# A change to a kernel

A Trainium2 kernel in raw Bass. Each change is traced through the code before it is run; then its result is given, and at the end why.

## The inputs

From the reference program:

~~~python
D_MODEL = 1024
BATCH = 1
SEQ = 512
DEPTH = 1
DEC_BATCH = 8
DEC_SEQ = 8
PAST_LEN = 2048
PAGE_SIZE = 128
HEAD_DIM = 64
D_ATTN = D_MODEL // 2
N_HEADS = D_ATTN // HEAD_DIM
N_KV_HEADS = N_HEADS // 4
GQA_GROUP = N_HEADS // N_KV_HEADS
KV_DIM = N_KV_HEADS * HEAD_DIM
N_BRANCH = 3
CMP_LEN = 32
CMP_STRIDE = 16
CMP_HIDDEN = HEAD_DIM
SEL_BLOCK = 64
N_SEL = 16
WINDOW = 512
ROT_DIM = HEAD_DIM // 4
ROPE_THETA = 500000.0
D_CONV = D_MODEL - D_ATTN
CONV_W = 3
D_MIX = D_ATTN + D_CONV
D_FF = ((8 * D_MODEL + 3 * 256 - 1) // (3 * 256)) * 256
N_IN = D_ATTN + 2 * N_BRANCH * KV_DIM + N_BRANCH * N_HEADS + 3 * D_CONV
Q_BLOCK = 64
EPS = 1e-6
NEG_INF = -1e30
SEL_BONUS = 1e3
kernel_name = 'hymba_nsa_shortconv_adaln_step'
~~~

The reference program's inputs, by name, type and shape:

~~~text
x_prompt: float32 [1, 512, 1024]
x_sample: float32 [8, 8, 1024]
cache_k_cmp: float32 [1, 160, 128, 2, 64]
cache_v_cmp: float32 [1, 160, 128, 2, 64]
cache_k_slc: float32 [1, 160, 128, 2, 64]
cache_v_slc: float32 [1, 160, 128, 2, 64]
state_k_win: float32 [1, 8, 512, 2, 64]
state_v_win: float32 [1, 8, 512, 2, 64]
state_conv: float32 [1, 8, 2, 512]
page_table: int32 [8, 16]
c_prompt: float32 [1, 1024]
c_sample: float32 [8, 1024]
w_ada: float32 [1, 1024, 6144]
b_ada: float32 [1, 6144]
ln1_g: float32 [1, 1024]
w_in: float32 [1, 1024, 2840]
q_norm_g: float32 [1, 64]
k_norm_g: float32 [1, 3, 64]
pe_cmp: float32 [1, 32, 64]
w_ck1: float32 [1, 2048, 64]
w_ck2: float32 [1, 64, 64]
w_cv1: float32 [1, 2048, 64]
w_cv2: float32 [1, 64, 64]
w_conv: float32 [1, 3, 512]
attn_out_g: float32 [1, 512]
conv_out_g: float32 [1, 512]
w_o: float32 [1, 1024, 1024]
ln2_g: float32 [1, 1024]
w_gu: float32 [1, 1024, 5632]
w_down: float32 [1, 2816, 1024]
~~~

## The kernel

This version passes the check below. Parts that the changes do not touch are left out, as marked.

~~~python
from contextlib import ExitStack
import concourse.bass as bass
import numpy as np
from concourse import mybir
ALU = mybir.AluOpType
ACT = mybir.ActivationFunctionType
AX = mybir.AxisListType.X
F32 = mybir.dt.float32
F32R = mybir.dt.float32r
I32 = mybir.dt.int32
U32 = mybir.dt.uint32
D = 1024
SEQ, NB, NQ = 512, 8, 8
TS = NB * NQ
TOK = SEQ + TS
HALF = TOK // 2
HD, NH, NKV, G = 64, 8, 2, 4
KV = NKV * HD
PAST = 2048
CH = PAST // 16
NC = CH - 1
PCH = SEQ // 16
PNC = PCH - 1
NF = 2816
NFT = NF // 128
# ... lines 26 to 29 left out
QS = HD ** -0.5
WR = 4
CR = 4
TM = [128, 128, 128, 128, TS]
TQ, TKC, TVC, TKS, TVS, TKW, TVW, TG, TEND = 0, 512, 640, 768, 896, 1024, 1152, 1280, 1304
C_ID, C_ROPE, C_ROPEC, C_CAUS, C_CMB, C_CM01, C_NEW, C_WIN, C_OVL, C_TRI, C_SEL, C_ONE, C_P8, C_END = np.cumsum(
# ... lines 36 to 39 left out
ADA_STEPS = 10
# ... lines 41 to 59 left out
    for gp in range(4):
# ... lines 61 to 73 left out
def plan_banks():
    ring, wide, low_ring, extra = [], [], [], []
# ... lines 76 to 86 left out
    for u in range(19):
        if u < 17:
            ring += [("xt", u + 1, i) for i in range(4)]
        if u < 18:
# ... lines 91 to 108 stand in the diff
        low_ring += [("pcS", t, 0), ("pcS", t, 1), ("pcPT", t, 0), ("pcPT", t, 1)]
        wide.append(("pO", t, 0))
        for br in range(2):
            wide.append(("pO", t, 1 + br))
# ... lines 113 to 118 left out
    before = len(ring)
# ... lines 120 to 150 left out
def decoder_kernel(nc, a, o):
# ... lines 152 to 154 left out
    with ExitStack() as ctx:
# ... lines 156 to 162 left out
        def sem(name):
            return ctx.enter_context(nc.semaphore(name))
        bank = [ctx.enter_context(nc.psum_tensor(f"bank{i}", [128, 512], F32)) for i in range(8)]
        bank_filled = [sem(f"bank_filled{i}") for i in range(8)]
        bank_free = [sem(f"bank_free{i}") for i in range(8)]
        cst = sb("cst", C_END)
# ... lines 169 to 171 left out
        kTc = hbuf[:, 0:2048].rearrange("p (b s n) -> p b s n", b=2, s=2)
        pT = hbuf[:, 2048:4096].rearrange("p (s n) -> p s n", s=16)
# ... lines 174 to 186 left out
        late = arena[:, CR * 2048:NFT * TOK]
        hcT = late[:, 0:4 * TOK].rearrange("p (f n) -> p f n", f=4)
        yrs = late[:, 4 * TOK:5 * TOK]
        modss = late[0:9, 0:2048]
# ... lines 191 to 199 stand in the diff
        osm = late[0:TS, 0:1536].rearrange("p (h c n) -> p h c n", h=8, c=3)
        otmp = late[:, 1536:2048]
        ulr = late[0:18, 3800:4312]
# ... lines 203 to 208 stand in the diff
        mem = sb("mem", 4 * TOK + 2048 + 7168)
        vTt = mem[:, 0:4 * TOK]
# ... lines 211 to 214 left out
        qTp = att[:, 0:2048].rearrange("p (g n) -> p g n", g=4)
        gbc = att[:, 5120:7168].rearrange("p (s n) -> p s n", s=2)
        qblk = att[:, 2048:2560]
        kTp = att[:, 2560:3584].rearrange("p (x n) -> p x n", x=2)
        kTn = att[:, 3584:3712].rearrange("p (x n) -> p x n", x=2)
        kcm = att[:, 3712:4864].rearrange("p (b n) -> p b n", b=9)
# ... lines 221 to 226 left out
        wnd = winb.rearrange("p (x b n) -> p x b n", x=2, b=2)
# ... lines 228 to 235 left out
        gat = sb("gat", 120)
        gate = gat[:, :].rearrange("p (t h c) -> p t h c", t=5, h=8)
        small = sb("small", 256)
        selb = sb("selb", 512)
# ... lines 240 to 261 left out
        consts_loaded, gains_loaded, c_loaded, comp_w_loaded, bias_loaded, conv_state_loaded, pages_loaded = (
            sem(n) for n in ("consts_loaded", "gains_loaded", "c_loaded", "comp_w_loaded", "bias_loaded",
                             "conv_state_loaded", "pages_loaded"))
# ... lines 265 to 272 stand in the diff
         c_exp, c_prob, c_group, sel_ready, s_min, s_exp, o_row, p_in, p_exp, p_prob, p_soft, attn_ready, a_square,
         a_root, a_ready, x1_ready, x1_square, x1_root, x1n_ready, dn_read, out_ready, hi_ready, lo_ready,
         h_low, h_high, h_low2) = (sem(n) for n in (
# ... lines 276 to 279 left out
        def ps(key):
            return bank[at[key][0]]
        def want_free(eng, key):
            b, n = at[key]
            if n:
                eng.wait_ge(bank_free[b], n)
        def want_filled(eng, key):
            b, n = at[key]
            eng.wait_ge(bank_filled[b], n + 1)
        def want_emptied(eng, key):
            b, n = at[key]
            eng.wait_ge(bank_free[b], n + 1)
        def fills(ins, key):
            ins.then_inc(bank_filled[at[key][0]], 1)
        def frees(ins, key):
            ins.then_inc(bank_free[at[key][0]], 1)
# ... lines 296 to 303 left out
        for gp in range(4):
            caches += [("cache_k_slc", 2 * gp + b, ("T", gp, 3, b)) for b in range(2)]
            caches += [("cache_v_slc", 2 * gp + b, ("O", gp, 0)) for b in range(2)]
        def cache(eng, i):
            eng.wait_ge(cache_loaded[i % CR], 16 * (i // CR + 1))
            return cring[:, i % CR, :].rearrange("p (s n) -> p s n", s=16)
# ... lines 310 to 349 left out
        def _(sp):
            for t in range(5):
                sp.dma_start(xs[0:TM[t], t, :], tok_rows("x_prompt", "x_sample", t)).then_inc(x_loaded[t], 16)
            for dst, c0, w in ((modss[:, 0:2048], 0, 2048), (modss2, 3 * D, 2048),
                               (grow[:, 0:D], 2 * D, D), (grow[:, D:2 * D], 5 * D, D)):
                sp.dma_start(dst, a["b_ada"][0:1, c0:c0 + w].to_broadcast([9, w])).then_inc(bias_loaded, 16)
            def load(i):
# ... lines 357 to 365 left out
                dst, k0, nk, w = wch[:, i % WR], 512 * kh, 4, 512
                if kind == "gu":
                    for x in range(2):
                        c0 = x * NF + 256 * n
# ... lines 370 to 373 left out
                src, c0 = a[{"ada": "w_ada", "in": "w_in", "cv": "w_in", "wo": "w_o", "dn": "w_down"}[kind]], 512 * n
                if kind == "in":
                    w = min(512, TEND - c0)
                if kind == "cv":
                    c0 = TEND + 512 * (0, 2, 1)[n]
# ... lines 379 to 387 left out
            def store(dst, src):
                sp.dma_start(dst, src).then_inc(stored, 16)
# ... lines 390 to 392 left out
            for c0, name in ((TKC, "p_k_cmp"), (TVC, "p_v_cmp")):
                sp.dma_start(out_rows(name), pj[:, 0:4, c0:c0 + 128]).then_inc(kvc_stored, 16)
# ... lines 395 to 406 left out
            sp.wait_ge(nrm_done, 6)
# ... lines 408 to 419 left out
            for gp in range(4):
                sp.wait_ge(o_row, gp + 1)
                sp.dma_start(o_rows[2 * gp:2 * gp + 2].rearrange("b h q n -> (b h q) n"),
                             orows[:, 192 * gp:192 * gp + 192]).then_inc(rows_out, 16)
            sp.wait_ge(rows_out, 64)
            for b in range(NB):
                sp.dma_start(late[NQ * b:NQ * b + NQ, 0:1536].rearrange("q (h n) -> q h n", h=8),
                             o_rows[b].rearrange("h q n -> q h n")).then_inc(rows_back, 16)
            want_filled(sp, ("O", 3, 1))
            for t in range(5):
                sp.dma_start(xin[0:TM[t], t, :], tok_rows("x_prompt", "x_sample", t)).then_inc(xin_loaded, 16)
            for i in range(done + WR, len(chunks)):
                load(i)
            for n in range(2):
                for t in range(5):
                    sp.wait_ge(out_ready, 5 * n + t + 1)
                    dst = o["y_prompt"][0, 128 * t:128 * t + 128, :] if t < 4 else o["y_sample"].rearrange("b q d -> (b q) d")
                    count += store(dst[:, 512 * n:512 * n + 512], xs[0:TM[t], t, 512 * n:512 * n + 512])
            sp.wait_ge(kvc_stored, 32)
            sp.wait_ge(stored, 16 * count)
        @block.gpsimd
        def _(pool):
            for b in range(NB):
                pt = a["page_table"]
# ... lines 444 to 456 stand in the diff
                slot = cring[:, i % CR, :]
                if b is None:
                    pool.wait_ge(kvc_stored, 32)
                    pool.dma_start(slot[0:PCH, :], o[name].rearrange("l b (c s) k d -> (l b c) (s k d)", s=16)
                                   ).then_inc(cache_loaded[i % CR], 16)
# ... lines 462 to 471 stand in the diff
                for k0, n, z, zl in hlo_at[1:]:
                    ins = low(pool, zl[:, :, cols], z[:, :, cols], hhi[:, k0:k0 + n, cols])
                ins.then_inc(h_low2, 1)
        def spread_chunks(copy, u, i, n):
# ... lines 476 to 481 left out
        def _(act):
            steps = [0]
            def link(ins):
                steps[0] += 1
                ins.then_inc(act_step, 1)
                act.wait_ge(act_step, steps[0])
            act.dma_start(cst[:, :], a["consts"]).then_inc(consts_loaded, 16)
# ... lines 489 to 496 left out
            act.dma_start(gains[:, 0:64], a["q_norm_g"].to_broadcast([128, 64])).then_inc(gains_loaded, 16)
# ... lines 498 to 522 left out
            for n in range(3):
# ... lines 524 to 526 left out
                for t in range(5):
                    want_filled(act, ("in", n, t))
                    dst, src = pj[0:TM[t], t, 512 * n:512 * n + w], ps(("in", n, t))[0:TM[t], 0:w]
                    if n == 0:
                        dst = dst.rearrange("p (g k d) -> p g k d", g=4, k=2)
                        src = src.rearrange("p (k g d) -> p g k d", k=2, g=4)
# ... lines 533 to 546 left out
            def nrm(i):
                act.wait_ge(nrm_square, i + 1)
                P, n = NORMS[i][1], NORMS[i][2]
                act.activation(small[0:P, 64:64 + n], small[0:P, 32:32 + n], ACT.Sqrt, bias=epst[0:P, 0:1], scale=1.0 / HD
                               ).then_inc(nrm_root, 1)
# ... lines 552 to 558 left out
            for u in range(18):
# ... lines 560 to 567 left out
                act.copy(half[:, :, 0:m], ps(("pre", u))[64:128, 0:2 * n].rearrange("p (k c) -> p k c", k=2)[:, :, 1:n]
                         ).then_inc(half_ready, 1)
                want_emptied(act, ("pre", u))
                if u:
# ... lines 572 to 579 stand in the diff
                want_filled(act, ("kct", i))
# ... lines 581 to 619 stand in the diff
                for hh in range(2):
                    want_filled(act, ("pcPT", t, hh))
                    frees(act.copy(ppTc[:, 4 * hh:4 * hh + 4, :],
                                   ps(("pcPT", t, hh))[0:PNC, :].rearrange("p (h n) -> p h n", h=4)), ("pcPT", t, hh))
                for br in range(2):
                    for i in range(NH + 1):
                        if i < NH:
                            want_emptied(act, ("pS", t, br, i))
                            w = 128 * (t + 1)
                            c0 = 128 + 8 * br + i
                            act.activation(psb[:, i % 2, 0:w], psb[:, i % 2, 0:w], ACT.Exp, bias=small[:, 144 + i:145 + i],
                                           scale=-1.0, accum_out=small[:, c0:c0 + 1]).then_inc(p_soft, 1)
# ... lines 632 to 707 left out
        def _(dve):
            steps = [0]
            def link(ins):
                steps[0] += 1
                ins.then_inc(dve_step, 1)
                dve.wait_ge(dve_step, steps[0])
# ... lines 714 to 716 left out
            dve.memset(qblk, 0.0).then_inc(cleared, 1)
# ... lines 718 to 722 left out
            def evac(key, dst, src):
                want_filled(dve, key)
                frees(dve.tensor_copy(dst, src), key)
# ... lines 726 to 752 left out
            for n in range(ADA_FIRST):
                ada_rows(n)
                if n == 3:
# ... lines 756 to 763 left out
                    for k in range(8):
                        dve.tensor_scalar(hT[:, k, 0:SEQ], hT[:, k, 0:SEQ], mod[:, 0, 0, k, 0:1], mod[:, 0, 1, k, 0:1],
                                          ALU.mult, ALU.add).then_inc(hT_ready, 1)
# ... lines 767 to 813 left out
            def norm_rope(i):
                name, P, n, t0, nt, nh, gain = NORMS[i]
                if name == "kcm":
                    for b in range(t0, t0 + nt):
                        want_emptied(dve, ("cmp", 2 * b))
                    v = kcm[0:P, t0:t0 + nt, :]
                else:
                    for t in range(t0, t0 + nt):
                        want_emptied(dve, ("in", {"q": 0, "ks": 1, "kw": 2}[name], t))
                    c0 = {"q": TQ, "ks": TKS, "kw": TKW}[name]
                    v = pj[0:P, t0:t0 + nt, c0:c0 + 64 * nh]
                v = v.rearrange("p t (h d) -> p t h d", h=nh)
                q = sqb[0:P, 0:64 * n].rearrange("p (t h d) -> p t h d", t=nt, h=nh)
                link(dve.tensor_tensor(q, v, v, ALU.mult))
                dve.tensor_reduce(small[0:P, 32:32 + n], q, AX, ALU.add).then_inc(nrm_square, 1)
                dve.wait_ge(nrm_root, i + 1)
                link(dve.reciprocal(small[0:P, 32:32 + n], small[0:P, 64:64 + n]))
                rs = small[0:P, 32:32 + n].rearrange("p (t h) -> p t h", t=nt).unsqueeze(3).to_broadcast([P, nt, nh, 64])
                link(dve.tensor_tensor(v, v, rs, ALU.mult))
                gn = gains[0:P, 64 * gain:64 * gain + 64].unsqueeze(1).unsqueeze(1).to_broadcast([P, nt, nh, 64])
                link(dve.tensor_tensor(v, v, gn, ALU.mult))
                if name == "kcm":
                    cs = cst[0:P, C_ROPEC:C_ROPEC + 16].unsqueeze(1).to_broadcast([P, nt, 16])
                else:
                    cs = cst[0:P, C_ROPE + 16 * t0:C_ROPE + 16 * (t0 + nt)].rearrange("p (t c) -> p t c", t=nt)
                cos, sin = (cs[:, :, x:x + 8].unsqueeze(2).to_broadcast([P, nt, nh, 8]) for x in (0, 8))
                x1, x2 = v[:, :, :, 0:8], v[:, :, :, 8:16]
                r = [ropb[0:P, 256 * j:256 * j + 8 * n].rearrange("p (t h d) -> p t h d", t=nt, h=nh) for j in range(4)]
                dve.tensor_tensor(r[0], x1, cos, ALU.mult)
                dve.tensor_tensor(r[1], x2, sin, ALU.mult)
                dve.tensor_tensor(r[2], x2, cos, ALU.mult)
                link(dve.tensor_tensor(r[3], x1, sin, ALU.mult))
                dve.tensor_tensor(x1, r[0], r[1], ALU.subtract)
                dve.tensor_tensor(x2, r[2], r[3], ALU.add).then_inc(nrm_done, 1)
                dve.wait_ge(nrm_done, i + 1)
# ... lines 849 to 858 left out
            for u in range(18):
# ... lines 860 to 868 left out
                frees(dve.tensor_tensor(half[:, :, 0:m], half[:, :, 0:m],
                                        ps(("pre", u))[0:64, 0:2 * n].rearrange("p (k c) -> p k c", k=2)[:, :, 0:m], ALU.add),
# ... lines 871 to 882 stand in the diff
                want_filled(dve, key)
                for k in range(2):
                    r = slice(64 * k, 64 * k + 64)
# ... lines 886 to 906 stand in the diff
                r1, r2 = (z.rearrange("p (j i) -> p j i", j=NC1) for z in (rk1, rk2))
                dve.tensor_tensor(r1, vi, vj, ALU.is_gt)
                link(dve.tensor_tensor(r2, vi, vj, ALU.is_equal))
                link(dve.tensor_tensor(rk2, rk2, cst[:, C_TRI:C_TRI + 900], ALU.mult))
                link(dve.tensor_tensor(rk1, rk1, rk2, ALU.add))
                link(dve.tensor_reduce(sel32[:, 1:31], r1, AX, ALU.add))
# ... lines 913 to 954 stand in the diff
                    key = ("O", gp, x)
# ... lines 956 to 964 left out
            for t in range(4):
# ... lines 966 to 988 left out
                def add_branch(x):
# ... lines 990 to 1003 left out
                    if x == 2:
                        dve.tensor_tensor(ov, ov, ot, ALU.add).then_inc(attn_ready, 1)
# ... lines 1006 to 1022 left out
            dve.wait_ge(rows_back, 128)
            ov = pj[0:TS, 4, 0:512].rearrange("p (h d) -> p h d", h=8)
            ot = otmp[0:TS, :].rearrange("p (h d) -> p h d", h=8)
            for x in range(3):
# ... lines 1027 to 1030 left out
                if x == 2:
                    dve.tensor_tensor(ov, ov, ot, ALU.add).then_inc(attn_ready, 1)
# ... lines 1033 to 1061 left out
            dve.wait_ge(stored, 16 * N_STORED)
            dve.wait_ge(kvc_stored, 32)
            dve.wait_ge(xin_loaded, 80)
            for n in range(2):
                cols = slice(512 * n, 512 * n + 512)
                for t in range(6):
                    if n and t:
                        second_norm(t - 1)
                    if t < 5:
# ... lines 1071 to 1076 left out
                        dve.tensor_tensor(xs[0:P, t, cols], x1t[0:P, i % 2, :], xin[0:P, t, cols], ALU.add).then_inc(x1_ready, 1)
# ... lines 1078 to 1118 left out
            for n in range(2):
                cols = slice(512 * n, 512 * n + 512)
                for t in range(5):
# ... lines 1122 to 1127 left out
                    dve.tensor_tensor(xs[0:P, t, cols], yt[0:P, i % 2, :], xs[0:P, t, cols], ALU.add).then_inc(out_ready, 1)
# ... lines 1129 to 1132 left out
        def _(pe):
            def turn(dst, src):
                P = src.shape[0]
                return pe.transpose(dst, src, ident[0:P, 0:P])
# ... lines 1137 to 1188 left out
            for n in range(3):
                w = min(512, TEND - 512 * n)
                for t in range(5):
                    key = ("in", n, t)
                    want_free(pe, key)
                    for kh in range(2):
                        wt = weights(pe, ("in", n, kh))
                        for k in range(4):
                            kk = 4 * kh + k
                            if n == 0 and t == 0:
                                pe.wait_ge(hT_ready, kk + 1)
# ... lines 1200 to 1235 left out
            for u in range(19):
# ... lines 1237 to 1247 left out
                if u:
                    key, m, x = ("cmp", u - 1), (NC if u <= 16 else PNC), (u - 1) % 2
                    want_free(pe, key)
                    pe.wait_ge(silu_ready, u)
                    for k in range(2):
# ... lines 1253 to 1267 stand in the diff
                    want_free(pe, key)
                    for t in (range(4), (4,))[s]:
                        c0 = 128 * (t % 4)
# ... lines 1271 to 1273 left out
            for x, c in enumerate((TKS, TKW)):
                key = ("kT", x)
                want_free(pe, key)
                for t in range(4):
                    ins = turn(ps(key)[:, 128 * t:128 * t + 128], pj[:, t, c:c + 128])
                fills(ins, key)
            want_free(pe, ("kTn",))
# ... lines 1281 to 1291 stand in the diff
                    bb = 2 * gp + b
# ... lines 1293 to 1302 stand in the diff
                fills(pe.matmul(ps(key)[:, 0:32], cpx, cst[0:NC, C_OVL:C_OVL + 32],
                                start=True, stop=True), key)
                key = ("cO", gp)
                want_free(pe, key)
                want_emptied(pe, ("cPT", gp))
                for b in range(2):
# ... lines 1309 to 1342 stand in the diff
                    bb = 2 * gp + b
# ... lines 1344 to 1349 stand in the diff
                    pe.wait_ge(s_exp, 2 * gp + (1 if i < 4 else 2))
                    if i < 5:
                        src = wsb[:, 0:512] if i == 4 else ssb[:, 512 * i:512 * i + 512]
                        for s in range(4):
                            ins = turn(ps(key)[:, 128 * s:128 * s + 128], src[:, 128 * s:128 * s + 128])
                    else:
# ... lines 1356 to 1376 stand in the diff
                want_emptied(pe, ("kT", x))
            for t in range(4):
# ... lines 1379 to 1404 left out
                for br in range(2):
                    okey = ("pO", t, 1 + br)
                    want_free(pe, okey)
                    for i in range(NH + 2):
                        if i < NH:
# ... lines 1410 to 1413 left out
                            n, kk = divmod(8 * (2 * t + br) + i, ADA_STEPS)
# ... lines 1415 to 1424 left out
                        if i >= 2:
                            h = i - 2
                            want_emptied(pe, ("pPT", t, br, h))
                            c0 = (TVS, TVW)[br] + 64 * (h // G)
# ... lines 1429 to 1440 left out
            def gate_rows(l):
                for n in range(2):
                    want_emptied(pe, ("ada", (4, 10)[l] + n))
                    for s in range(2):
                        key, P = ("gate", l, n, s), (128, TS)[s]
                        want_free(pe, key)
                        c0 = 1024 * l + 512 * n
# ... lines 1448 to 1451 left out
            def project_out(n, t):
# ... lines 1453 to 1455 left out
                for kk in range(8):
                    wt = weights(pe, ("wo", n, kk // 4))
                    src = oT if kk < 4 else vT
# ... lines 1459 to 1497 left out
            for n in range(2):
                for kc in range(6):
# ... lines 1500 to 1502 left out
                    for t in range(5):
# ... lines 1504 to 1506 left out
                        ins = products(ps(key)[0:TM[t], :],
                                       [((hi[:, cols], lo[:, cols]), (wv[:, 0, 512 * k:512 * k + 512], wv[:, 1, 512 * k:512 * k + 512]))
                                        for k, (hi, lo) in enumerate(acts)], kc == 0, kc == 5)
                        if kc == 5:
                            fills(ins, key)
# ... lines 1512 to 1519 stand in the diff
        "pe_cmp", "w_ck1", "w_ck2", "w_cv1", "w_cv2", "w_conv", "attn_out_g", "conv_out_g", "w_o", "ln2_g", "w_gu", "w_down"]
_OUTS = [("y_prompt", (1, SEQ, D)), ("y_sample", (NB, NQ, D))]
# ... lines 1522 to 1532 left out
    arrays, ins, outs = {}, {}, {}
# ... lines 1534 to 1537 left out
        ins[name] = nc.dram_tensor(f"in_{name}", x.shape, _mybir.dt.from_np(x.dtype), kind="ExternalInput").ap()
# ... lines 1539 to 1543 left out
~~~

## The check

Each version is built for the chip and then run in the instruction-level simulator with its race detector on. The run must end, and the outputs must be finite and agree with the reference within bounds. A version can fail by a data race, a semaphore race, a deadlock, NaN or inf, wrong values, a read of memory that it has not written, or a refusal by the build. The simulator fills memory that was never written with NaN and refuses most reads of bytes that still belong to an earlier tile. The race detector takes semaphore waits and drains, with what follows from them, as order. Queue order serves between TensorE's matmuls and transposes, except in the row-tile case below; on another engine it does not order a compute instruction's write after an earlier compute instruction's read, whatever the distance. It also counts as data races, when nothing orders them, two engines on one PSUM bank and 32-partition quadrant, reads included; two matmuls from different row tiles of one tiling mode into one bank and quadrant; and two Pool instructions in which different Q7 cores both read or both write the same 16 partitions, the cores being counted from each operand's start partition. A wait on an engine's compute instruction covers its earlier compute instructions. Most reads of SBUF or PSUM bytes last written under another tensor's name are refused, padding included.

## Change 1, to the kernel above

~~~diff
--- before.py
+++ after.py
@@ -91,18 +91,23 @@
             ring.append(("pre", u))
         if u:
             ring.append(("cmp", u - 1))
-    ring += [("kct", i) for i in range(3)]
     ring += [("qT", g, s) for g in range(4) for s in range(2)]
     ring += [("kT", x) for x in range(2)] + [("kTn",)]
+    ring += [("kct", i) for i in range(3)]
+    def turned(gp, c):
+        return [("T", gp, c, b) for b in range(2)]
+    ring += [("cS", 0)] + turned(0, 0) + [("cPT", 0)] + turned(0, 1) + [("imp", 0)]
+    wide.append(("cO", 0))
     for gp in range(4):
-        ring += [("cS", gp), ("cPT", gp), ("imp", gp)]
-        wide.append(("cO", gp))
-    for gp in range(4):
-        for c in range(5):
-            ring += [("T", gp, c, b) for b in range(2)]
-            if c:
-                ring.append(("S", gp, c - 1))
+        more = gp < 3
+        ring += [("S", gp, 0)] + turned(gp, 2) + [("S", gp, 1)]
+        ring += [("cS", gp + 1)] * more
+        ring += turned(gp, 3) + [("S", gp, 2)] + turned(gp, 4) + [("S", gp, 3)]
+        ring += [("cPT", gp + 1)] * more
         ring += [("S", gp, 4), ("Sn", gp)]
+        if more:
+            ring += turned(gp + 1, 0) + turned(gp + 1, 1) + [("imp", gp + 1)]
+            wide.append(("cO", gp + 1))
         ring += [("PT", gp, i) for i in range(6)]
         wide += [("O", gp, 0), ("O", gp, 1)]
     for t in range(4):
@@ -191,9 +196,6 @@
         sqb = late[:, 0:2048]
         ropb = late[:, 2048:3072]
         ssb, wsb = late[:, 0:2112], late[:, 2112:2688]
-        csb, ctb, rk1, rk2 = late[:, 0:NC], late[0:NC, 128:256], late[:, 256:1156], late[:, 1156:2056]
-        cpg = late[0:NC, 2056:2088].rearrange("p (a q) -> p a q", a=4)
-        cpx = late[0:NC, 3072:3200]
         pTw = late[:, 2688:3200].rearrange("p (s n) -> p s n", s=4)
         psb = late[:, 2688:3712].rearrange("p (s n) -> p s n", s=2)
         x1t = late[:, 2688:3712].rearrange("p (s n) -> p s n", s=2)
@@ -203,6 +205,9 @@
         uvT = sb("uvT", 4 * TOK)
         uT = uvT[:, :].rearrange("p (f n) -> p f n", f=4)
         oT = uT
+        rk1, rk2 = uvT[:, 768:1668], late[:, 3200:4100]
+        csb, ctb, cpx = uvT[:, 1668:1668 + NC], uvT[0:NC, 1800:1928], uvT[0:NC, 1928:2056]
+        cpg = uvT[0:NC, 2056:2088].rearrange("p (a q) -> p a q", a=4)
         crow, scrow = uvT[0:9, 0:D], uvT[0:9, D:2 * D]
         sgb = uvT[:, 0:2 * TOK].rearrange("p (s n) -> p s n", s=2)
         yt = uvT[:, 2 * TOK:2 * TOK + 1024].rearrange("p (s n) -> p s n", s=2)
@@ -265,8 +270,9 @@
         x_loaded = [sem(f"x_loaded{t}") for t in range(5)]
         w_loaded = [sem(f"w_loaded{i}") for i in range(WR)]
         cache_loaded = [sem(f"cache_loaded{i}") for i in range(CR)]
-        win_loaded, xin_loaded, rows_back, rows_out, stored, kvc_stored = (
-            sem(n) for n in ("win_loaded", "xin_loaded", "rows_back", "rows_out", "stored", "kvc_stored"))
+        win_loaded = [sem(f"win_loaded{i}") for i in range(2)]
+        xin_loaded, rows_back, rows_out, stored, kvc_stored = (
+            sem(n) for n in ("xin_loaded", "rows_back", "rows_out", "stored", "kvc_stored"))
         dve_step, act_step = sem("dve_step"), sem("act_step")
         (cleared, scrow_ready, x_square, x_root, xn_ready, idx_ready, hT_ready, u_end_ready, y_ready, y_square, y_inv,
          vT_ready, v_scaled, half_ready, pre_ready, silu_ready, nrm_square, nrm_root, nrm_done, gate_exp, gates_ready,
@@ -444,13 +450,13 @@
                 pool.dma_start(pti[:, b:b + 1], bass.AP(pt.tensor, 16 * b, [[1, 16], [0, 8], [1, 1]])).then_inc(pages_loaded, 16)
             pool.wait_ge(idx_ready, 1)
             loaded = 0
-            def window(gp):
-                for x, w in enumerate("kv"):
-                    if gp:
-                        want_filled(pool, ("O", gp - 1, 1))
-                    for b in range(2):
-                        pool.dma_start(wnd[:, x, b, :], a[f"state_{w}_win"][0, 2 * gp + b].rearrange("(c s) k d -> c (s k d)", s=4)
-                                       ).then_inc(win_loaded, 16)
+            def window(gp, x):
+                if gp:
+                    want_filled(pool, (("T", gp - 1, 4, 1), ("O", gp - 1, 1))[x])
+                for b in range(2):
+                    pool.dma_start(wnd[:, x, b, :],
+                                   a[f"state_{'kv'[x]}_win"][0, 2 * gp + b].rearrange("(c s) k d -> c (s k d)", s=4)
+                                   ).then_inc(win_loaded[x], 16)
             for i, (name, b, last) in enumerate(caches):
                 if i >= CR:
                     want_filled(pool, caches[i - CR][2])
@@ -462,10 +468,8 @@
                 else:
                     pool.indirect_dma_start(slot, None, a[name].rearrange("l n (c s) k d -> (l n c) (s k d)", s=16),
                                             bass.IndirectOffsetOnAxis(idx[:, b:b + 1], 0)).then_inc(cache_loaded[i % CR], 16)
-                if i == 18:
-                    window(0)
-                if i >= 22 and (i - 22) % 4 == 0:
-                    window((i - 18) // 4)
+                if i >= 18 and i % 2 == 1:
+                    window((i - 18) // 4, (i - 18) % 4 // 2)
             for t in range(4):
                 pool.wait_ge(h_high, t + 1)
                 cols = slice(128 * t, 128 * t + 128)
@@ -572,8 +576,13 @@
                     want_filled(act, ("cmp", u - 1))
                 x = u % 2
                 act.activation(slu[:, :, 0:m], half[:, :, 0:m], ACT.Silu, bias=pebt[:, x:x + 1]).then_inc(silu_ready, 1)
-            nrm(6)
-            nrm(7)
+            for g in range(G):
+                want_filled(act, ("qT", g, 0))
+                frees(act.copy(qTp[:, g, :], ps(("qT", g, 0))[:, :]), ("qT", g, 0))
+            for x in range(2):
+                want_filled(act, ("kT", x))
+                frees(act.copy(kTp[:, x, :], ps(("kT", x))[:, :]), ("kT", x))
+            nrm(8)
             act.activation(gat[:, 0:96].rearrange("p (t n) -> p t n", t=4), pj[:, 0:4, TG:TEND], ACT.Exp, scale=-1.0).then_inc(gate_exp, 1)
             act.activation(gat[0:TS, 96:120], pj[0:TS, 4, TG:TEND], ACT.Exp, scale=-1.0).then_inc(gate_exp, 1)
             for i in range(3):
@@ -581,39 +590,53 @@
                 nb, m = (4, NC) if i < 2 else (1, PNC)
                 frees(act.copy(kcT[:, 4 * i:4 * i + nb, 0:m],
                                ps(("kct", i))[:, :].rearrange("p (b n) -> p b n", b=4)[:, 0:nb, 0:m]), ("kct", i))
-            for g in range(G):
-                want_filled(act, ("qT", g, 0))
-                frees(act.copy(qTp[:, g, :], ps(("qT", g, 0))[:, :]), ("qT", g, 0))
-            for x in range(2):
-                want_filled(act, ("kT", x))
-                frees(act.copy(kTp[:, x, :], ps(("kT", x))[:, :]), ("kT", x))
-            for gp in range(4):
+            def cmp_exp(gp):
                 want_emptied(act, ("cS", gp))
                 act.activation(csb, csb, ACT.Exp, bias=small[:, 100:101], scale=-1.0, accum_out=small[:, 101:102]).then_inc(c_exp, 1)
+            def cmp_turned(gp):
                 want_filled(act, ("cPT", gp))
                 if gp:
                     want_filled(act, ("cO", gp - 1))
                 frees(act.copy(ctb, ps(("cPT", gp))[0:NC, 0:128]), ("cPT", gp))
+            def cmp_rows(gp):
                 want_filled(act, ("cO", gp))
                 for i in range(4):
                     r = slice(32 * i, 32 * i + 32)
                     ins = act.copy(orow[r, gp, 0, :], ps(("cO", gp))[r, 64 * (i % 2):64 * (i % 2) + 64])
                 frees(ins, ("cO", gp))
+            def key_part(gp, c):
+                want_filled(act, ("T", gp, c, 0))
+                if c >= 2:
+                    want_filled(act, ("S", gp, c - 2))
+                elif gp:
+                    want_filled(act, ("S", gp - 1, c + 3))
+                frees(act.copy(kTc[:, 0, c % 2, :], ps(("T", gp, c, 0))[:, :]), ("T", gp, c, 0))
+            cmp_exp(0)
+            key_part(0, 0)
+            cmp_turned(0)
+            key_part(0, 1)
+            cmp_rows(0)
             for gp in range(4):
-                for c in range(5):
-                    want_filled(act, ("T", gp, c, 0))
-                    if c >= 2:
-                        want_filled(act, ("S", gp, c - 2))
-                    elif gp:
-                        want_filled(act, ("S", gp - 1, c + 3))
-                    frees(act.copy(kTc[:, 0, c % 2, :], ps(("T", gp, c, 0))[:, :]), ("T", gp, c, 0))
+                more = gp < 3
+                key_part(gp, 2)
+                if more:
+                    cmp_exp(gp + 1)
+                key_part(gp, 3)
+                key_part(gp, 4)
+                if more:
+                    cmp_turned(gp + 1)
                 act.wait_ge(s_min, gp + 1)
                 act.activation(ssb, ssb, ACT.Exp, bias=small[:, 112:113], scale=-1.0, accum_out=small[:, 114:115]).then_inc(s_exp, 1)
                 act.activation(wsb, wsb, ACT.Exp, bias=small[:, 113:114], scale=-1.0, accum_out=small[:, 115:116]).then_inc(s_exp, 1)
+                if more:
+                    key_part(gp + 1, 0)
+                    key_part(gp + 1, 1)
                 for i in (0, 2, 4):
                     want_filled(act, ("PT", gp, i))
                     dst = pTw if i == 4 else pT[:, 4 * i:4 * i + 4, :]
                     frees(act.copy(dst, ps(("PT", gp, i))[:, :].rearrange("p (s n) -> p s n", s=4)), ("PT", gp, i))
+                if more:
+                    cmp_rows(gp + 1)
             for t in range(4):
                 act.wait_ge(p_in, t + 1)
                 act.activation(pct[:, :], pct[:, :], ACT.Exp, scale=QS).then_inc(p_exp, 1)
@@ -871,12 +894,6 @@
                       ("pre", u))
             cmp_evac(16)
             cmp_evac(17)
-            norm_rope(6)
-            norm_rope(7)
-            dve.wait_ge(gate_exp, 2)
-            for z in (gat[:, 0:96], gat[0:TS, 96:120]):
-                link(dve.tensor_scalar(z, z, 1.0, None, ALU.add))
-                link(dve.reciprocal(z, z))
             qv = qblk.rearrange("p (b k g q) -> p b k g q", b=8, k=2, g=4)
             for g in range(G):
                 key = ("qT", g, 1)
@@ -886,21 +903,30 @@
                     ins = dve.tensor_copy(qv[r, :, k, g, :], ps(key)[r, 0:TS].rearrange("p (b q) -> p b q", b=8))
                 frees(ins, key)
             evac(("kTn",), kTn, ps(("kTn",))[:, 0:128].rearrange("p (x n) -> p x n", x=2))
-            for gp in range(4):
+            norm_rope(8)
+            dve.wait_ge(gate_exp, 2)
+            for z in (gat[:, 0:96], gat[0:TS, 96:120]):
+                link(dve.tensor_scalar(z, z, 1.0, None, ALU.add))
+                link(dve.reciprocal(z, z))
+            def cmp_scores(gp):
                 key = ("cS", gp)
                 want_filled(dve, key)
                 if gp:
                     want_filled(dve, ("cPT", gp - 1))
                 frees(dve.tensor_tensor_reduce(csb, ps(key)[:, 0:NC], cst[:, C_CAUS:C_CAUS + NC], -QS, 3e38, ALU.add, ALU.min,
                                                small[:, 100:101]), key)
+            def cmp_probs(gp):
                 dve.wait_ge(c_exp, gp + 1)
                 link(dve.reciprocal(small[:, 102:103], small[:, 101:102]))
                 dve.tensor_scalar(csb, csb, small[:, 102:103], None, ALU.mult).then_inc(c_prob, 1)
+            def cmp_groups(gp):
                 want_emptied(dve, ("cPT", gp))
                 link(dve.tensor_reduce(cpg, ctb.rearrange("p (a g q) -> p a q g", a=4, g=4), AX, ALU.add))
                 dve.tensor_copy(cpx.rearrange("p (a g q) -> p a g q", a=4, g=4), cpg.unsqueeze(2).to_broadcast([NC, 4, 4, 8])
                                 ).then_inc(c_group, 1)
+            def cmp_importance(gp):
                 evac(("imp", gp), imps[:, :], ps(("imp", gp))[:, 1:31])
+            def cmp_select(gp):
                 want_emptied(dve, ("imp", gp))
                 vi = imps[:, :].unsqueeze(1).to_broadcast([128, NC1, NC1])
                 vj = imps[:, :].unsqueeze(2).to_broadcast([128, NC1, NC1])
@@ -913,42 +939,67 @@
                 link(dve.tensor_scalar(sel32[:, 1:31], sel32[:, 1:31], NSEL_FREE - 0.5, NEG, ALU.is_gt, ALU.mult))
                 link(dve.tensor_copy(selb[:, 128 * gp:128 * gp + 128].rearrange("p (j c) -> p j c", j=32),
                                      sel32[:, :].unsqueeze(2).to_broadcast([128, 32, 4])))
+            def key_part(gp, c):
+                if c >= 2:
+                    want_filled(dve, ("S", gp, c - 2))
+                elif gp:
+                    want_filled(dve, ("S", gp - 1, c + 3))
+                evac(("T", gp, c, 1), kTc[:, 1, c % 2, :], ps(("T", gp, c, 1))[:, :])
+            def masked(key, dst, src, mask, col):
+                want_filled(dve, key)
+                return dve.tensor_tensor_reduce(dst, src, mask, -QS, 3e38, ALU.add, ALU.min, small[:, 104 + col:105 + col])
+            def scores(gp, c):
+                key = ("S", gp, c)
+                if c < 4:
+                    m = selb[:, 128 * gp:128 * gp + 128].unsqueeze(1).to_broadcast([128, 4, 128])
+                    ins = masked(key, ssb[:, 512 * c:512 * c + 512].rearrange("p (s n) -> p s n", s=4),
+                                 ps(key)[:, :].rearrange("p (s n) -> p s n", s=4), m, c)
+                else:
+                    ins = masked(key, wsb[:, 0:512], ps(key)[:, :], cst[:, C_WIN:C_WIN + 512], 5)
+                frees(ins, key)
+            dve.wait_ge(stored, 16 * N_STORED)
+            cmp_scores(0)
+            key_part(0, 0)
+            cmp_probs(0)
+            key_part(0, 1)
+            cmp_groups(0)
+            cmp_importance(0)
+            cmp_select(0)
             for gp in range(4):
+                more = gp < 3
                 if gp:
                     want_filled(dve, ("PT", gp - 1, 5))
-                def masked(key, dst, src, mask, col):
-                    want_filled(dve, key)
-                    return dve.tensor_tensor_reduce(dst, src, mask, -QS, 3e38, ALU.add, ALU.min, small[:, 104 + col:105 + col])
-                def scores(c):
-                    key = ("S", gp, c)
-                    if c < 4:
-                        m = selb[:, 128 * gp:128 * gp + 128].unsqueeze(1).to_broadcast([128, 4, 128])
-                        ins = masked(key, ssb[:, 512 * c:512 * c + 512].rearrange("p (s n) -> p s n", s=4),
-                                     ps(key)[:, :].rearrange("p (s n) -> p s n", s=4), m, c)
-                    else:
-                        ins = masked(key, wsb[:, 0:512], ps(key)[:, :], cst[:, C_WIN:C_WIN + 512], 5)
-                    frees(ins, key)
-                for c in range(5):
-                    if c >= 2:
-                        want_filled(dve, ("S", gp, c - 2))
-                    elif gp:
-                        want_filled(dve, ("S", gp - 1, c + 3))
-                    evac(("T", gp, c, 1), kTc[:, 1, c % 2, :], ps(("T", gp, c, 1))[:, :])
-                    if c:
-                        scores(c - 1)
-                scores(4)
+                scores(gp, 0)
+                key_part(gp, 2)
+                scores(gp, 1)
+                if more:
+                    cmp_scores(gp + 1)
+                key_part(gp, 3)
+                scores(gp, 2)
+                key_part(gp, 4)
+                if more:
+                    cmp_probs(gp + 1)
+                scores(gp, 3)
+                scores(gp, 4)
                 nm = cst[:, C_NEW + 64 * gp:C_NEW + 64 * gp + 64]
                 masked(("Sn", gp), ssb[:, 2048:2112], ps(("Sn", gp))[:, 0:64], nm, 4)
                 frees(masked(("Sn", gp), wsb[:, 512:576], ps(("Sn", gp))[:, 64:128], nm, 6), ("Sn", gp))
                 want_emptied(dve, ("Sn", gp))
                 dve.tensor_reduce(small[:, 112:113], small[:, 104:109], AX, ALU.min)
                 dve.tensor_reduce(small[:, 113:114], small[:, 109:111], AX, ALU.min).then_inc(s_min, 1)
+                if more:
+                    cmp_groups(gp + 1)
+                    key_part(gp + 1, 0)
+                    key_part(gp + 1, 1)
+                    cmp_importance(gp + 1)
                 for i in (1, 3, 5):
                     key = ("PT", gp, i)
                     if i == 5:
                         evac(key, pTn, ps(key)[0:TS, 0:256].rearrange("p (x n) -> p x n", x=2))
                     else:
                         evac(key, pT[:, 4 * i:4 * i + 4, :], ps(key)[:, :].rearrange("p (s n) -> p s n", s=4))
+                if more:
+                    cmp_select(gp + 1)
                 dve.wait_ge(s_exp, 2 * gp + 2)
                 link(dve.reciprocal(small[:, 116:118], small[:, 114:116]))
                 for x in range(2):
@@ -1253,15 +1304,7 @@
                         ins = pe.matmul(ps(key)[0:m, 64 * k:64 * k + 64], slu[:, k, 0:m], w2[:, 64 * x:64 * x + 64],
                                         start=True, stop=True)
                     fills(ins, key)
-            pe.wait_ge(nrm_done, 8)
-            for i in range(3):
-                key = ("kct", i)
-                want_free(pe, key)
-                for b in range(4 * i, min(4 * i + 4, 9)):
-                    m = NC if b < 8 else PNC
-                    c0 = 128 * (b - 4 * i)
-                    ins = turn(ps(key)[:, c0:c0 + m], kcm[0:m, b, :])
-                fills(ins, key)
+            pe.wait_ge(nrm_done, 6)
             for g in range(G):
                 for s in range(2):
                     key = ("qT", g, s)
@@ -1281,11 +1324,20 @@
             for x, c in enumerate((TKS, TKW)):
                 ins = turn(ps(("kTn",))[:, 64 * x:64 * x + 64], pj[0:TS, 4, c:c + 128])
             fills(ins, ("kTn",))
+            pe.wait_ge(nrm_done, 9)
+            for i in range(3):
+                key = ("kct", i)
+                want_free(pe, key)
+                for b in range(4 * i, min(4 * i + 4, 9)):
+                    m = NC if b < 8 else PNC
+                    c0 = 128 * (b - 4 * i)
+                    ins = turn(ps(key)[:, c0:c0 + m], kcm[0:m, b, :])
+                fills(ins, key)
             for g in range(G):
                 want_emptied(pe, ("qT", g, 1))
             for i in range(3):
                 want_emptied(pe, ("kct", i))
-            for gp in range(4):
+            def cmp_scores(gp):
                 key = ("cS", gp)
                 want_free(pe, key)
                 for b in range(2):
@@ -1293,10 +1345,12 @@
                     ins = pe.matmul(ps(key)[64 * b:64 * b + 64, 0:NC], qblk[:, 64 * bb:64 * bb + 64], kcT[:, bb, 0:NC],
                                     start=True, stop=True)
                 fills(ins, key)
+            def cmp_turn(gp):
                 key = ("cPT", gp)
                 want_free(pe, key)
                 pe.wait_ge(c_prob, gp + 1)
                 fills(turn(ps(key)[0:NC, 0:128], csb), key)
+            def cmp_values(gp):
                 key = ("imp", gp)
                 want_free(pe, key)
                 pe.wait_ge(c_group, gp + 1)
@@ -1309,34 +1363,29 @@
                     ins = pe.matmul(ps(key)[64 * b:64 * b + 64, 0:128], ctb[:, 64 * b:64 * b + 64], vcm[0:NC, 2 * gp + b, :],
                                     start=True, stop=True)
                 fills(ins, key)
-            want_emptied(pe, ("kTn",))
-            for gp in range(4):
-                i0 = 18 + 4 * gp
-                def score(c):
-                    key = ("S", gp, c)
+            def turn_keys(gp, c):
+                for b in range(2):
+                    key = ("T", gp, c, b)
                     want_free(pe, key)
-                    for b in range(2):
-                        want_emptied(pe, ("T", gp, c, b))
-                    for b in range(2):
-                        bb = 2 * gp + b
-                        ins = pe.matmul(ps(key)[64 * b:64 * b + 64, :], qblk[:, 64 * bb:64 * bb + 64], kTc[:, b, c % 2, :],
-                                        start=True, stop=True)
+                    if c < 4:
+                        kk = cache(pe, 18 + 4 * gp + b)[:, 4 * c:4 * c + 4, :]
+                    else:
+                        pe.wait_ge(win_loaded[0], 32 * (gp + 1))
+                        kk = wnd[:, 0, b, :].rearrange("p (s n) -> p s n", s=4)
+                    for i in range(4):
+                        ins = turn(ps(key)[:, 128 * i:128 * i + 128], kk[:, i, :])
                     fills(ins, key)
-                for c in range(5):
-                    for b in range(2):
-                        key = ("T", gp, c, b)
-                        want_free(pe, key)
-                        if c < 4:
-                            kk = cache(pe, i0 + b)[:, 4 * c:4 * c + 4, :]
-                        else:
-                            pe.wait_ge(win_loaded, 64 * (gp + 1))
-                            kk = wnd[:, 0, b, :].rearrange("p (s n) -> p s n", s=4)
-                        for i in range(4):
-                            ins = turn(ps(key)[:, 128 * i:128 * i + 128], kk[:, i, :])
-                        fills(ins, key)
-                    if c:
-                        score(c - 1)
-                score(4)
+            def score(gp, c):
+                key = ("S", gp, c)
+                want_free(pe, key)
+                for b in range(2):
+                    want_emptied(pe, ("T", gp, c, b))
+                for b in range(2):
+                    bb = 2 * gp + b
+                    ins = pe.matmul(ps(key)[64 * b:64 * b + 64, :], qblk[:, 64 * bb:64 * bb + 64], kTc[:, b, c % 2, :],
+                                    start=True, stop=True)
+                fills(ins, key)
+            def score_new(gp):
                 key = ("Sn", gp)
                 want_free(pe, key)
                 for b in range(2):
@@ -1344,6 +1393,7 @@
                     ins = pe.matmul(ps(key)[64 * b:64 * b + 64, 0:128], qblk[:, 64 * bb:64 * bb + 64],
                                     kTn.rearrange("p x n -> p (x n)"), start=True, stop=True)
                 fills(ins, key)
+            def turn_probs(gp):
                 for i in range(6):
                     key = ("PT", gp, i)
                     want_free(pe, key)
@@ -1356,21 +1406,51 @@
                         turn(ps(key)[0:TS, 0:128], ssb[:, 2048:2112])
                         ins = turn(ps(key)[0:TS, 128:256], wsb[:, 512:576])
                     fills(ins, key)
+            def values(gp):
                 for i in range(6):
                     want_emptied(pe, ("PT", gp, i))
                 for x in range(2):
                     key = ("O", gp, x)
                     want_free(pe, key)
+                    if x:
+                        pe.wait_ge(win_loaded[1], 32 * (gp + 1))
                     for b in range(2):
                         r = slice(64 * b, 64 * b + 64)
                         if x:
                             vv, pp, ns, vc = wnd[:, 1, b, :].rearrange("p (s n) -> p s n", s=4), pTw, 4, TVW
                         else:
-                            vv, pp, ns, vc = cache(pe, i0 + 2 + b), pT, 16, TVS
+                            vv, pp, ns, vc = cache(pe, 20 + 4 * gp + b), pT, 16, TVS
                         for s in range(ns):
                             pe.matmul(ps(key)[r, 0:128], pp[:, s, r], vv[:, s, :], start=s == 0, stop=False)
                         ins = pe.matmul(ps(key)[r, 0:128], pTn[:, x, r], pj[0:TS, 4, vc:vc + 128], start=False, stop=True)
                     fills(ins, key)
+            want_emptied(pe, ("kTn",))
+            cmp_scores(0)
+            turn_keys(0, 0)
+            cmp_turn(0)
+            turn_keys(0, 1)
+            cmp_values(0)
+            for gp in range(4):
+                more = gp < 3
+                score(gp, 0)
+                turn_keys(gp, 2)
+                score(gp, 1)
+                if more:
+                    cmp_scores(gp + 1)
+                turn_keys(gp, 3)
+                score(gp, 2)
+                turn_keys(gp, 4)
+                score(gp, 3)
+                if more:
+                    cmp_turn(gp + 1)
+                score(gp, 4)
+                score_new(gp)
+                if more:
+                    turn_keys(gp + 1, 0)
+                    turn_keys(gp + 1, 1)
+                    cmp_values(gp + 1)
+                turn_probs(gp)
+                values(gp)
             for g in range(G):
                 want_emptied(pe, ("qT", g, 0))
             for x in range(2):
@@ -1512,8 +1592,9 @@
                     if kc < 5:
                         ins.then_inc(dn_read, 1)
 NORMS = [("q", 128, 32, 0, 4, 8, 0), ("q", TS, 8, 4, 1, 8, 0), ("ks", 128, 8, 0, 4, 2, 2), ("ks", TS, 2, 4, 1, 2, 2),
-         ("kw", 128, 8, 0, 4, 2, 3), ("kw", TS, 2, 4, 1, 2, 3), ("kcm", NC, 16, 0, 8, 2, 1), ("kcm", PNC, 2, 8, 1, 2, 1)]
-NORM_AT = [0, 1, 2, 3, 4, 5]
+         ("kw", 128, 8, 0, 4, 2, 3), ("kw", TS, 2, 4, 1, 2, 3), ("kcm", NC, 8, 0, 4, 2, 1),
+         ("kcm", NC, 8, 4, 4, 2, 1), ("kcm", PNC, 2, 8, 1, 2, 1)]
+NORM_AT = [0, 1, 2, 3, 4, 5, 10, 17]
 N_STORED = 3 + 1 + 1 + 2 + 8 + 2 + 1 + 8 + 2
 _INS = ["x_prompt", "x_sample", "cache_k_cmp", "cache_v_cmp", "cache_k_slc", "cache_v_slc", "state_k_win", "state_v_win",
         "state_conv", "page_table", "c_prompt", "c_sample", "w_ada", "b_ada", "ln1_g", "w_in", "q_norm_g", "k_norm_g",
~~~

### Trace

1. Hunks in order.
 - `plan_banks`: reorders kct after qT/kT/kTn and interleaves cS/cPT/imp/cO with T/S/Sn/PT/O.
 - Views: rk1, csb, ctb, cpx, cpg move from `late` to `uvT`; rk2 becomes `late[:, 3200:4100]`.
 - `win_loaded` becomes two semaphores; Pool's `window(gp, x)` is issued at odd i from 19.
 - Activation: qT/kT copies move before `nrm(8)` and kct; compressed work for gp+1 is interleaved into gp.
 - Vector: norms 6 and 7 leave the tail, `norm_rope(8)` follows kTn, a `stored` wait is added, the group loop is pipelined.
 - TensorE: the same pipelining, kct after `nrm_done` 9.
 - `NORMS` gains an entry, `NORM_AT` gains 10 and 17.

2. Bank plan against TensorE order. TensorE starts with cS0, T(0,0), cPT0, T(0,1), imp0, cO0. Each gp then fills S0, T2, S1, cS', T3, S2, T4, S3, cPT', S4, Sn, T0', T1', imp', cO', PT0-5, O0, O1. The ring list reads the same, and wide reads cO', O0, O1. kct follows kTn in both. The number of entries in ring and wide is unchanged, so later positions and `before` do not shift.

3. Extents. TOK is 576, so uvT has 2304 columns; the highest new end is 2088. csb ends at 1795, ctb begins at 1800, cpx at 1928, cpg at 2056: disjoint. `late` has 12672 - 8192 = 4480 columns and rk2 ends at 4100. pTw ends at 3200, so rk2 only touches it at the edge; the later psb and x1t do overlap rk2. No SBUF is added.

4. Does rk2 destroy `ulr = late[0:18, 3800:4312]` before it is stored? Vector is rk2's only writer, and `dve.wait_ge(stored, 16 * N_STORED)` now precedes `cmp_scores(0)`. N_STORED is 28. The outputs add to `stored` only after `out_ready`, so 448 means exactly the earlier stores. Can the wait hang? From the o_row waits to the end of the sync stream, the only `stored` increments are those outputs, so the 28 come earlier, before any o_row wait. The printed gate there is `nrm_done` 6, from norms at u = 0..5. Lines 408 to 419 are left out; the printed lines show no dependence on the group loop.

5. uT's readers are in left-out conv code, which precedes the u loop; oT is filled only after all groups. With 512 prompt tokens there are 8 blocks of 64 and 16 may be selected, so prompt ranking has no need of rk1. Vector writes csb in full before any read; ctb, cpg, cpx, rk1 and rk2 are also written first within the group. Nothing printed contradicts the lifetimes.

6. Early norms. Norm 6 takes kcm blocks 0..3 and waits on emptied cmp 0, 2, 4, 6. The tail still runs cmp_evac(16) and (17) after 18 trips, so trip u evacuates about u-2: cmp 6 goes at u = 8, before 10. Norm 7 needs cmp 14, which goes at u = 16, before 17. Norm 8 needs cmp 16, evacuated in the tail. The dispatch through `NORM_AT` is in left-out lines, but it already served indices 0..5 with the same Activation handshake. Widths: 8 heads-blocks give sqb 512 columns and ropb pieces of 64, within their regions.

7. Tail order. TensorE waits `nrm_done` 6, then qT, kT, kTn. Activation frees qT(.,0) and kT; Vector frees qT(.,1) and kTn, then norm 8 and Activation's `nrm(8)` meet. `nrm_done` 9 then opens kct, which Activation copies after the gate exponentials. Each wait points backwards; no cycle.

8. Keys slot hazard. `key_part(gp+1, 0)` overwrites kTc slot 0, last read by S(gp,4), but its explicit wait names S(gp,3). Is this a race? It also waits for T(gp+1,0,b) filled, and TensorE turns that after `score(gp, 4)`. The Trainium skill's TensorE page states that matmuls complete in program order, so that fill covers S4. For c = 1, slot 1, S3 is also earlier. T2, T3 and T4 wait S0, S1 and S2. Closed.

9. Compressed buffers across groups. csb for gp+1 is written after cPT(gp) filled, hence after TensorE read it and after c_prob. small column 101 is rewritten only after cS' is freed, by when Vector's linked reciprocal has finished. ctb is rewritten after cO(gp) filled; that matmul waited for c_group, which covers Vector's reduce. cpx is rewritten after imp(gp) was evacuated. imps is rewritten after the previous linked comparison. selb of gp+1 is linked before scores(gp+1,0).

10. Deadlock trial with six ring banks, middle trip. Number the fills S0=1, T2=2,3, S1=4, cS'=5, T3=6,7, S2=8, T4=9,10, S3=11, cPT'=12, S4=13, Sn=14, T0'=15,16, T1'=17,18, imp'=19, PT=20..25. S3 needs cS' freed: Vector does that before key 3. cPT' needs T3a freed and c_prob; Vector's `cmp_probs` follows key 4, and its c_exp comes from Activation after key 2. T1'b needs cPT' freed by `cmp_turned`, which precedes the s_min wait. imp' needs S4 freed and c_group; `cmp_groups` follows s_min. PT0 needs Sn freed; PT1 needs T0'a, which Activation frees after the s_exp pair and before its PT copies. PT5 needs imp' evacuated, before Vector's PT copies. The actual ring size is left out; with four banks the same edges (imp' on T0'a, PT0 on T0'b) still point backwards. The prologue and last trip (`more` false) are matched on all three engines.

11. Wide banks. If wide has two, O(gp,1) reuses a bank behind cO(gp+1), which Activation frees in `cmp_rows(gp+1)` after PT4. Activation waits on no O there, so no cycle.

12. Output rows. The sync queue sends `orows` after o_row gp+1, and it includes Activation's branch 0. `cmp_rows(gp+1)` precedes Activation's key_part(gp+1,2); its free is awaited by score(gp+1,2), whose engine then fills O(gp+1), which leads Vector to o_row. Ordered; gp = 0 is ordered by the same route.

13. Pool loads. i = 19 gives window(0,0), 21 gives (0,1), 23 gives (1,0), 33 gives (3,1): eight calls. window(1,0) waits T(0,4,1), the last read of window keys; window(1,1) waits O(0,1). Per semaphore 32 arrives per group, and the next pair is issued only after TensorE has waited for 32(gp+1), so the shared-semaphore hazard in the Trainium skill's DMA page does not arise between groups. Within a pair, both full counts are required. Cache 22 and 23 wait T(0,3,.), so T(1,0) is fed before values(0); 24 waits O(0,0), which does not need it. No cycle.

14. ssb and wsb of gp+1 are written after PT(gp,5) filled, covering the turns. pT and pTw copies wait for PT(gp), issued after values(gp-1) on TensorE. All moved operands start at partition 0, and GpSimd touches none of them.

15. Weighing: no fault was found. The riskiest new access is rk2 over ulr together with csb/rk1 over uT, closed for the store by `dve.wait_ge(stored, 16 * N_STORED)`. The residual risk lies in left-out conv and norm-dispatch lines. The forecast is a pass.

Verdict before the run: it passes the check (chance of passing: 85 in 100).

### Result

The version passed the check.

## Why change 1 passed

A near version deadlocked:

~~~text
DeadlockException: Deadlock detected!
simulate(): machine quiescent with 14 timeline(s) still parked — deadlock:
  Core 0: PE waits for PL, PL waits for PE.
  Core 0: PE is stuck at I-5279 (Matmult, kernel.py:1185): cache_loaded3 (Sem135) is 80 and must be >= 96. PL I-429 (DMACopy, kernel.py:468) would add 16, but comes 5 instructions after I-421, where PL is stuck; 2 more instructions would add to it.
  Core 0: PL is stuck at I-421 (DMACopy, kernel.py:457): bank_filled7 (Sem107) is 0 and must be >= 2. PE I-5300 (Matmult, kernel.py:1361) would add 1, but comes 17 instructions after I-5279, where PE is stuck; 11 more instructions would add to it.
[cut]
~~~

From that version to this one (the hunks that bear on the fault; 4 others are left out):

~~~diff
--- before.py
+++ after.py
@@ -450,11 +451,11 @@
             pool.wait_ge(idx_ready, 1)
             loaded = 0
-            def window(gp):
-                for x, w in enumerate("kv"):
-                    if gp:
-                        want_filled(pool, ("O", gp - 1, 1))
-                    for b in range(2):
-                        pool.dma_start(wnd[:, x, b, :], a[f"state_{w}_win"][0, 2 * gp + b].rearrange("(c s) k d -> c (s k d)", s=4)
-                                       ).then_inc(win_loaded, 16)
+            def window(gp, x):
+                if gp:
+                    want_filled(pool, (("T", gp - 1, 4, 1), ("O", gp - 1, 1))[x])
+                for b in range(2):
+                    pool.dma_start(wnd[:, x, b, :],
+                                   a[f"state_{'kv'[x]}_win"][0, 2 * gp + b].rearrange("(c s) k d -> c (s k d)", s=4)
+                                   ).then_inc(win_loaded[x], 16)
             for i, (name, b, last) in enumerate(caches):
                 if i >= CR:
@@ -468,8 +469,6 @@
                     pool.indirect_dma_start(slot, None, a[name].rearrange("l n (c s) k d -> (l n c) (s k d)", s=16),
                                             bass.IndirectOffsetOnAxis(idx[:, b:b + 1], 0)).then_inc(cache_loaded[i % CR], 16)
-                if i == 18:
-                    window(0)
-                if i >= 22 and (i - 22) % 4 == 0:
-                    window((i - 18) // 4)
+                if i >= 18 and i % 2 == 1:
+                    window((i - 18) // 4, (i - 18) % 4 // 2)
             for t in range(4):
                 pool.wait_ge(h_high, t + 1)
@@ -926,6 +925,7 @@
                 dve.tensor_copy(cpx.rearrange("p (a g q) -> p a g q", a=4, g=4), cpg.unsqueeze(2).to_broadcast([NC, 4, 4, 8])
                                 ).then_inc(c_group, 1)
+            def cmp_importance(gp):
+                evac(("imp", gp), imps[:, :], ps(("imp", gp))[:, 1:31])
             def cmp_select(gp):
-                evac(("imp", gp), imps[:, :], ps(("imp", gp))[:, 1:31])
                 want_emptied(dve, ("imp", gp))
                 vi = imps[:, :].unsqueeze(1).to_broadcast([128, NC1, NC1])
@@ -991,4 +992,5 @@
                     key_part(gp + 1, 0)
                     key_part(gp + 1, 1)
+                    cmp_importance(gp + 1)
                 for i in (1, 3, 5):
                     key = ("PT", gp, i)
~~~

The easiest break is Pool's issue order. TensorE now turns the next group's keys before the current group's values: in the loop, `turn_keys(gp + 1, 0)` stands ahead of `values(gp)`. For gp = 0 that needs caches 22 and 23.

In the near version `window(1)` ran right after i = 22, and its first load waited for `("O", gp - 1, 1)`, that is O(0,1). Cache 23 lies behind it. It uses slot 23 % 4 = 3 and its reader waits for 16 * (23 // 4 + 1) = 96. The message shows just this: `cache_loaded3` at 80, needing 96, with Pool stuck on `bank_filled7` at 0, needing 2. The code decides it: O(0,1) is filled only in `values(0)`, behind the stuck turn.

This version calls `window` only at odd i (`if i >= 18 and i % 2 == 1`), so caches 22 and 23 precede any such wait. The key half waits for T(0,4,1), filled earlier. In the kernel before the change, all of group 0's values preceded T(1,0), so the same wait was harmless.

The near version also evacuated imp' after Vector's PT copies. With a six-bank ring, PT5 reuses imp's bank, so a second cycle is likely; not run. `cmp_importance(gp + 1)` before the copies removes it.

On a chip. No chip run of this version is shown, and a pass in the simulator leaves that open.

The trace in hindsight. The forecast was right. Step 13 decided it: it places windows at i = 19, 21, 23 through 33, eight calls, and sees that caches 22 and 23 feed T(1,0) "before values(0)". Step 10 recounts correctly: T1'b at 18 on cPT' at 12, imp' at 19 on S4 at 13, PT5 at 25 on imp' at 19, and it names the evacuation before Vector's PT copies, which the near version did only after them. Steps 4, 5, 6 and 10 lean on left-out lines: the store sequence, uT's readers, the norm dispatch and the ring size. The pass settles those doubts for the simulator run.

To carry over. When software pipelining moves a consumer of the next group's loads ahead of the current group's last step, check that no wait on that last step sits earlier in the loading engine's queue than those loads, and that each reused bank is freed before the wait that needs it.
